# Latent-attention layer and gated-delta layer, each followed by a convolutional FFN

A Trainium2 kernel in Tile, and a series of changes to it. Each change is traced through the code, then its result is given.

The kernel keeps the activations of 256 positions in SBUF as `h` and streams weights through `raw`, splitting them into `wh` and `wl` so that three matmuls approximate an fp32 product. The gated-delta part runs under a manual schedule: `ORDER` lists the projection groups `q`, `v`, `z` and `o` for eight blocks of four heads, and generators spawned from `Flow` issue the remaining work between those groups. Generators wait for each other with `until` and `mark`, have `Flow` count the four `m` and four `acc` PSUM banks, and pace themselves with `yield`. For each block `gdn_decays` builds the decay factors in `at` and `nl`, `gdn_qk` turns `nl` into a triangular system, `gdn_invert` and `gdn_merge` form its inverse in `ut`, and `gdn_heads` solves with it. Slots and completion waits follow the tile dependencies, so the order in which the generators issue reads and first writes has to be consistent with the number of buffers per tag.

## The inputs

The reference program's inputs, by name, type and shape:

~~~text
x: float32 [1, 256, 2048]
positions: int32 [1, 256]
mla_norm: float32 [1, 2048]
mla_w_in: float32 [1, 2048, 1088]
mla_q_norm: float32 [1, 512]
mla_kv_norm: float32 [1, 512]
mla_w_uq: float32 [1, 512, 3072]
mla_w_ukv: float32 [1, 512, 4096]
mla_w_o: float32 [1, 2048, 2048]
gdn_norm: float32 [1, 2048]
gdn_w_in: float32 [1, 2048, 12352]
gdn_conv_w: float32 [1, 4, 8192]
gdn_a_log: float32 [1, 32]
gdn_dt_bias: float32 [1, 32]
gdn_out_norm: float32 [1, 128]
gdn_w_o: float32 [1, 4096, 2048]
ffn_norm: float32 [2, 2048]
ffn_w_up: float32 [2, 2048, 11264]
ffn_conv_w: float32 [2, 3, 11264]
ffn_conv_b: float32 [2, 11264]
ffn_w_down: float32 [2, 5632, 2048]
final_norm: float32 [2048]
~~~

## The kernel

This version passes the check below. Parts that the changes do not touch are left out, as marked.

~~~python
import math
import numpy as np
import concourse.bacc as _bacc
import concourse.bass as bass
import concourse.tile as tile
from concourse import mybir
from concourse.bass_utils import run_bass_kernel_spmd
F32 = mybir.dt.float32
F32R = mybir.dt.float32r
I32 = mybir.dt.int32
AF = mybir.ActivationFunctionType
ALU = mybir.AluOpType
E = mybir.EngineType
ENGINES = {E.PE, E.Activation, E.DVE, E.Pool, E.SP}
AX = mybir.AxisListType
PSUM = bass.MemoryType.PSUM
DRAM = bass.MemoryType.DRAM
P = 128
T = 256
D = 2048
KD = D // P
EPS = 1e-6
MLA_H = 16
RANK = 512
NOPE = 128
ROPE = 64
QK = NOPE + ROPE
THETA = 10000.0
QKH = 16
VH = 32
KEY = 2048
VAL = 4096
CONV_DIM = 2 * KEY + VAL
DFF = 5632
NFT = 2 * DFF // P
NEG = -3.0e38
WB = 4
ORDER = "q0 v0 q1 z0 v1 q2 z1 v2 q3 o0 z2 v3 o1 q4 z3 v4 q5 o2 z4 v5 q6 o3 q7 z5 v6 o4 v7 z6 o5 z7 o6 o7"
V_MLA = 0
V_GDN = V_MLA + 16
V_FFN = V_GDN + 16
V_FIN = V_FFN + 32
V_QN = V_FIN + 16
V_KVN = V_QN + 4
V_ON = V_KVN + 4
V_FCW = V_ON + 1
V_FCB = V_FCW + 2 * 3 * NFT
V_GCW = V_FCB + 2 * NFT
V_ALOG = V_GCW + 4 * (CONV_DIM // P)
V_DTB = V_ALOG + 1
NV = V_DTB + 1
C_ID = 0
C_TRI = 128
C_REST = 256
C_CMASK = 384
C_FREQ = 512
C_SIGN = 513
C_AB = 514
NCONST = 515
def shape_consts():
    c = np.zeros((P, NCONST), np.float32)
    i = np.arange(P)
    c[:, C_ID:C_ID + P] = np.eye(P)
    c[:, C_TRI:C_TRI + P] = i[:, None] <= i[None, :]
    c[:, C_REST:C_REST + P] = i[:, None] > i[None, :]
    c[:, C_CMASK:C_CMASK + P] = np.where(i[None, :] <= i[:, None], 0.0, NEG)
    f = THETA ** (-np.arange(0, ROPE, 2, dtype=np.float64) / ROPE)
    c[:, C_FREQ] = f.astype(np.float32)[i % 32]
    c[:, C_SIGN] = np.where((i // 32) % 2 == 0, -1.0, 1.0)
    c[:, C_AB] = np.where(i < 96, -1.0, 1.0)
    return c
def bc(ap, pos, n):
    a = ap.unsqueeze(pos)
    s = list(a.shape)
    s[pos] = n
    return a.broadcast_to(s)
class Flow:
    def __init__(self, trunk):
        self.t = trunk
        self.steps, self.tasks, self.events = [], [], set()
        self.now = 0
        self.used = {"acc": 0, "m": 0}
    def step(self, load, products, opens=False, needs=None):
        self.steps.append([load, products, opens, needs, None])
    def banks(self, n):
        while self.used["m"] + n > 4:
            yield 1
        self.used["m"] += n
    def release(self, n, of="m"):
        self.used[of] -= n
    def mark(self, *e):
        self.events.add(e)
    def until(self, *e):
        while e not in self.events:
            yield 1
    def spawn(self, gen, wait=1):
        self.tasks.append([self.now + wait, gen])
    def run_tasks(self):
        for task in list(self.tasks):
            if task[0] <= self.now:
                r = next(task[1], None)
                if r is None:
                    self.tasks.remove(task)
                else:
                    task[0] = self.now + r
# ... lines 106 to 125 left out
class Trunk:
    def __init__(self, tc, d, pools):
        self.tc, self.nc, self.d = tc, tc.nc, d
        self.cp, self.wp, self.hp, self.sp, self.acc, self.mp, self.dp = pools
        self.uid = 0
    def n(self, s):
        self.uid += 1
        return f"{s}_{self.uid}"
    def misc(self):
        return self.mp.tile([P, 512], F32, tag="m", name=self.n("m"))
    def setup(self):
        nc, cp = self.nc, self.cp
        self.const = cp.tile([P, NCONST], F32, name="const")
        self.vec = cp.tile([P, NV], F32, name="vec")
        self.h = [self.hp.tile([P, 4, T], F32, name=f"h{g}", tag=f"h{g}") for g in range(4)]
# ... lines 141 to 147 left out
        for nm, v in (("d", 1.0 / D), ("r", 1.0 / RANK)):
            t = cp.tile([P, P], F32, name=f"ones_{nm}")
            nc.gpsimd.memset(t, v)
            self.ones[nm] = t
        self.eps = {}
        for i, v in enumerate((EPS,)):
            t = cp.tile([P, 1], F32, name=f"eps{i}")
            nc.gpsimd.memset(t, v)
            self.eps[v] = t
        t = cp.tile([P, 1], F32, name="warm")
        nc.scalar.activation(t, self.eps[EPS], AF.Identity)
        self.x2 = [self.hp.tile([P, 4, 2, T], F32R, name=f"x2{g}", tag=f"x2{g}") for g in range(4)]
    def weights(self, src, shape, views=None, split=None):
        return self.split(self.load(src, shape), split or shape, views)
    def load(self, src, shape):
        raw = self.wp.tile([P] + shape, F32, tag="raw", name=self.n("raw"), bufs=5)
        for part, sv in (src if isinstance(src, list) else [(slice(None), src)]):
            self.nc.sync.dma_start(raw[:, :, part], sv)
        return raw
    def split(self, raw, shape, views=None):
        nc = self.nc
        wh = self.wp.tile([P] + shape, F32R, tag="wh", name=self.n("wh"), bufs=WB)
        wl = self.wp.tile([P] + shape, F32R, tag="wl", name=self.n("wl"), bufs=WB)
        for dst, of in views or ((lambda t: t, lambda t: t),):
            nc.scalar.activation(dst(wh), of(raw), AF.Copy)
            nc.vector.tensor_tensor(dst(wl), of(raw), dst(wh).bitcast(F32), ALU.subtract)
        return wh, wl
    def chunk(self, w, r0, c0, nk=2, cols=512, views=None):
        return self.weights(w[r0:r0 + nk * P, c0:c0 + cols].rearrange("(k p) m -> p k m", p=P), [nk, cols], views)
    def mm3(self, ps, ws, xs, start, stop):
        wh, wl = ws
        xh, xl = xs
        mm = self.nc.tensor.matmul
        mm(ps, wh, xh, start=start, stop=False, skip_group_check=True)
        mm(ps, wh, xl, start=False, stop=False, skip_group_check=True)
        mm(ps, wl, xh, start=False, stop=stop, skip_group_check=True)
    def banks(self):
        return [self.acc.tile([P, 512], F32, tag="acc", name=self.n("acc")) for _ in range(2)]
    def columns(self, ps, wt, k0, first, last, xs, nk=2):
        wh, wl = wt
        for k in range(nk):
            xh, xl = xs(k0 + k)
            for n in range(4):
                c = slice(n * P, n * P + P)
                self.mm3(ps[n // 2][:, (n % 2) * T:(n % 2) * T + T],
                         (wh[:, k, c], wl[:, k, c]), (xh, xl),
                         first and k == 0 and n % 2 == 0, last and k == nk - 1)
    def wide(self, w, r0, c0, nk, x2, ps=None, last=True):
        mm = self.nc.tensor.matmul
        first = ps is None
        if first:
            ps = [(self.acc if n % 2 else self.mp).tile([P, 512], F32, tag="acc" if n % 2 else "m",
# ... lines 200 to 211 left out
    def x_of(self, k):
        x = self.x2[k // 4][:, k % 4]
        return x[:, 0, :], x[:, 1, :]
    def group_d(self, w, c0, before=None):
        ps = self.banks()
        self.rows(ps, w, 0, c0, KD, self.x_of, before=before)
        return ps
    def rows(self, ps, w, r0, c0, nk, xs, first=True, last=True, before=None):
        for k in range(0, nk, 2):
            if before:
                before(k)
            self.columns(ps, self.chunk(w, r0 + k * P, c0), k, first and k == 0, last and k == nk - 2, xs)
    def norm_begin(self):
        self.sq = self.sp.tile([P, T], F32, tag="sqacc", name=self.n("sqacc"))
    def split_scaled(self, hi, lo, src, w0, tiles):
        nc = self.nc
        for n in tiles:
            nc.scalar.activation(hi[:, n, :], src[:, n, :], AF.Identity, scale=self.vec[:, w0 + n:w0 + n + 1])
        for n in tiles:
            nc.vector.scalar_tensor_tensor(lo[:, n, :], src[:, n, :], self.vec[:, w0 + n:w0 + n + 1],
                                           hi[:, n, :].bitcast(F32), ALU.mult, ALU.subtract)
    def sumsq(self, dst, src, first):
        nc = self.nc
        s = self.sp.tile([P, 4, T], F32, tag="sq4", name=self.n("sq4"))
        nc.gpsimd.tensor_tensor(s, src, src, ALU.mult)
        nc.gpsimd.tensor_tensor(s[:, 0:2, :], s[:, 0:2, :], s[:, 2:4, :], ALU.add)
        if first:
            nc.gpsimd.tensor_tensor(dst, s[:, 0, :], s[:, 1, :], ALU.add)
        else:
            nc.gpsimd.tensor_tensor(s[:, 0, :], s[:, 0, :], s[:, 1, :], ALU.add)
            nc.gpsimd.tensor_tensor(dst, dst, s[:, 0, :], ALU.add)
    def norm_group(self, g, w0):
        self.split_scaled(self.x2[g][:, :, 0, :], self.x2[g][:, :, 1, :], self.h[g], w0 + 4 * g, range(4))
        self.sumsq(self.sq, self.h[g], g == 0)
    def rsqrt(self, dst, sq, ones, eps):
        n = sq.free_size()
        ps = self.misc()
        self.nc.tensor.matmul(ps[:, :n], self.ones[ones], sq, start=True, stop=True)
        self.nc.scalar.activation(dst, ps[:, :n], AF.Sqrt, bias=self.eps[eps])
        self.nc.vector.reciprocal(dst, dst)
    def norm_end(self):
        if self.sq is None:
            return
        self.rstd = self.sp.tile([P, T], F32, tag="rstd", name=self.n("rstd"), bufs=2)
        self.rsqrt(self.rstd, self.sq, "d", EPS)
        self.sq = None
    def residual(self, g, ps):
        for b in range(2):
            hv = self.h[g][:, 2 * b:2 * b + 2, :]
            self.nc.vector.tensor_tensor(hv, ps[b].rearrange("p (n t) -> p n t", t=T), hv, ALU.add)
    def rope_tables(self, pool):
        nc, c = self.nc, self.const
        pi = self.sp.tile([P, T], I32, tag="ropet", name="pos_i", bufs=2)
        nc.gpsimd.dma_start(pi, self.d["positions"].broadcast_to([P, T]))
        a = self.sp.tile([P, T], F32, tag="ropes", name="ang", bufs=2)
        k = self.sp.tile([P, T], F32, tag="ropet", name="angk", bufs=2)
# ... lines 268 to 281 left out
        self.cos = pool.tile([P, T], F32, name="cos")
        self.sin = pool.tile([P, T], F32, name="sin")
# ... lines 284 to 289 left out
    def rope(self, dst, x):
        nc = self.nc
        s = self.sp.tile([P, T], F32, tag="ropes", name=self.n("ropes"), bufs=2)
        t = self.sp.tile([P, T], F32, tag="ropet", name=self.n("ropet"), bufs=2)
        for a, b in ((0, 1), (1, 0), (2, 3), (3, 2)):
            nc.scalar.activation(s[32 * a:32 * a + 32, :], x[32 * b:32 * b + 32, :], AF.Copy)
        nc.vector.tensor_tensor(t, x, self.cos, ALU.mult)
        nc.gpsimd.tensor_tensor(s, s, self.sin, ALU.mult)
        nc.gpsimd.tensor_tensor(dst, t, s, ALU.add)
    def latent(self, ps, w0, nm):
        nc = self.nc
        c = self.mla.tile([P, 4, T], F32, tag="lat", name=f"lat_{nm}")
        hi = self.mla.tile([P, 4, T], F32R, name=f"lath_{nm}")
        lo = self.mla.tile([P, 4, T], F32R, name=f"latl_{nm}")
# ... lines 304 to 306 left out
        s = self.mla.tile([P, T], F32, tag="latsq", name=self.n("latsq"))
        self.sumsq(s, c, True)
        r = self.mla.tile([P, T], F32, tag="latr", name=self.n("latr"))
        self.rsqrt(r, s, "r", EPS)
        nc.vector.tensor_tensor(c, c, bc(r, 1, 4), ALU.mult)
        self.split_scaled(hi, lo, c, w0, range(4))
        return lambda k: (hi[:, k, :], lo[:, k, :])
    def mla_q(self, b, pr):
        w = self.d["mla_w_uq"]
# ... lines 316 to 347 left out
    def attention(self, b):
# ... lines 349 to 354 left out
        s0 = self.mla.tile([P, 4, P], F32, tag="s0", name=f"s0_{b}")
        s1 = self.mla.tile([P, 4, T], F32, tag="s1", name=f"s1_{b}")
        def score(dst, hh, qs, ke):
            mm(dst, qn[:, hh, qs], kn[:, hh, 0:ke], start=True, stop=False)
            mm(dst, qr[:, hh // 2, qs], kr[:, hh % 2, 0:ke], start=False, stop=True)
# ... lines 360 to 370 left out
        st = self.mla.tile([P, 2, 4], F32, tag="smax", name=f"smax_{b}")
        z = self.mla.tile([P, 2, 4], F32, tag="ssum", name=f"ssum_{b}")
# ... lines 373 to 380 left out
        pt = self.mla.tile([P, 4, 3, P], F32, tag="pt", name=f"pt_{b}")
# ... lines 382 to 386 left out
        oh = self.mla.tile([P, 4, T], F32R, tag="oh", name=f"oh_{b}", bufs=2)
        ol = self.mla.tile([P, 4, T], F32R, tag="ol", name=f"ol_{b}", bufs=2)
# ... lines 389 to 399 left out
    def mla_out(self, b, o, final):
        for g in range(4):
            ps = self.banks()
            self.rows(ps, self.d["mla_w_o"], b * 512, g * 512, 4, o)
            self.residual(g, ps)
            if final is not None:
                self.norm_group(g, final)
    def mla_layer(self, pool):
# ... lines 408 to 410 left out
        def arrive(k):
            g, n = k // 4, k % 4
            self.load_x(g, n)
            self.split_scaled(self.x2[g][:, :, 0, :], self.x2[g][:, :, 1, :], self.h[g], V_MLA + 4 * g, range(n, n + 2))
            if n == 2:
                self.sumsq(self.sq, self.h[g], g == 0)
# ... lines 417 to 431 left out
        krx = pool.tile([P, T], F32, name="krx")
        krr = pool.tile([P, T], F32, name="krr")
        self.kr = pool.tile([P, 2, T], F32, name="kr")
        nc.gpsimd.memset(self.kr, 0.0)
        nc.vector.tensor_tensor(krx, ps[:, 0:T], self.rstd, ALU.mult)
        self.rope(krr, krx)
        for e in range(2):
            nc.gpsimd.tensor_copy(self.kr[64 * e:64 * e + 64, e, :], krr[64 * e:64 * e + 64, :])
        for nm, shape in (("qn", [4, T]), ("qr", [2, T]), ("kn", [4, T]), ("v", [2, 4, P])):
            setattr(self, nm, [pool.tile([P] + shape, F32, name=f"{nm}{i}") for i in range(2)])
        def heads(b):
            for pr in range(2):
                self.mla_q(b, pr)
            for pr in range(2):
                self.mla_kv(b, pr)
# ... lines 447 to 449 left out
        for b in range(4):
            if b < 3:
                heads(b + 1)
                o2 = self.attention(b + 1)
            self.mla_out(b, o, V_FFN if b == 3 else None)
            if b < 3:
                o = o2
    def ffn_conv(self, layer, ps, tile0):
        nc = self.nc
        u = self.ffn.tile([P, 4, T + 2], F32, tag="u", name=self.n("u"), bufs=2)
        self.norm_end()
        c = self.ffn.tile([P, 4, T], F32, tag="conv", name=self.n("conv"), bufs=4)
        nc.gpsimd.memset(u[:, :, 0:2], 0.0)
        for n in range(4):
            nc.scalar.activation(u[:, n, 2:], ps[n][:, T:], AF.Copy)
            nc.vector.tensor_tensor(u[:, n, 2:], ps[n][:, 0:T], u[:, n, 2:], ALU.add)
        nc.gpsimd.tensor_tensor(u[:, :, 2:], u[:, :, 2:], bc(self.rstd, 1, 4), ALU.mult)
        for n in range(4):
            w = lambda i: self.vec[:, V_FCW + (layer * 3 + i) * NFT + tile0 + n:][:, 0:1]
# ... lines 469 to 473 left out
    def ffn_pair(self, layer, j):
        nc = self.nc
        w = self.d["ffn_w_up"][layer]
        x2 = lambda k: self.x2[k // 4][:, k % 4]
        g = self.ffn_conv(layer, self.wide(w, 0, j * 512, KD, x2), 4 * j)
        nc.scalar.activation(g, g, AF.Silu)
        u = self.ffn_conv(layer, self.wide(w, 0, DFF + j * 512, KD, x2), DFF // P + 4 * j)
        nc.vector.tensor_tensor(u, u, g, ALU.mult)
        a = self.ffn.tile([P, 4, 2, T], F32R, tag="a", name=self.n("a"), bufs=6)
        nc.scalar.activation(a[:, :, 0, :], u, AF.Copy)
        nc.vector.tensor_tensor(a[:, :, 1, :], u, a[:, :, 0, :].bitcast(F32), ALU.subtract)
        return a
# ... lines 486 to 497 left out
    def ffn_layer(self, layer, pool, final):
        self.ffn = pool
        self.ffn_down(layer, 0, [self.ffn_pair(layer, j) for j in range(5)], None)
        acts = [self.ffn_pair(layer, j) for j in range(5, 11)]
        self.norm_begin()
        self.ffn_down(layer, 5, acts, final)
    def gdn_norms(self, sq):
# ... lines 505 to 516 left out
        self.f.release(1)
        self.f.mark("rstd")
    def gdn_gates(self, ps):
        nc = self.nc
        yield from self.f.until("rstd")
        yield 1
        tl = lambda i: self.sp.tile([P, T], F32, tag=("ropes", "ropet")[i % 2], name=f"gate{i}", bufs=2)
# ... lines 524 to 531 left out
        al = self.g.tile([P, 1], F32, name="al")
# ... lines 533 to 549 left out
        gt = self.g.tile([P, 2, 64], F32, name="gt")
# ... lines 551 to 561 left out
        row = self.sp.tile([VH, T], F32, tag="ropes", name="grow", bufs=2)
# ... lines 563 to 571 left out
        v.tensor_copy(self.cneg[:, 1, :], ps[:, 64:64 + VH])
        nc.gpsimd.dma_start(self.grow, row)
        self.f.release(1)
        self.f.mark("gates")
    def gdn_conv(self, ps, tiles, nm, after):
        nc = self.nc
        yield from self.f.until("rstd")
        while not self.us:
            yield 1
        u = self.us.pop(0)
        for b in range(2):
            nc.vector.tensor_tensor(u[:, 2 * b:2 * b + 2, 3:], ps[b].rearrange("p (n t) -> p n t", t=T),
                                    bc(self.rstd, 1, 2), ALU.mult)
        self.f.release(2, "acc")
        yield 1
        yield from self.f.until(*after)
        dst = self.g.tile([P, 4, T], F32, tag=nm, name=self.n(nm))
        for n in range(4):
            w = lambda i: self.vec[:, V_GCW + i * (CONV_DIM // P) + tiles[n]:][:, 0:1]
            nc.scalar.activation(dst[:, n, :], u[:, n, 3:T + 3], AF.Identity, scale=w(3))
            for i in (2, 1, 0):
                nc.vector.scalar_tensor_tensor(dst[:, n, :], u[:, n, i:T + i], w(i), dst[:, n, :], ALU.mult, ALU.add)
            yield 1
        self.us.append(u)
        yield 1
        nc.scalar.activation(dst, dst, AF.Silu)
        yield 1
        return dst
    def gdn_decays(self, b):
        nc = self.nc
        at = self.g.tile([P, 4, 3, P], F32, tag="at", name=f"at_{b}", bufs=3)
        nl = self.g.tile([P, 4, 2, P], F32, tag="nl", name=f"nl_{b}", bufs=2)
        self.at[b], self.nl[b] = at, nl
        src = self.grow[4 * b:4 * b + 4, :].partition_broadcast(P)
        nc.sync.dma_start(at[:, :, 0:2, :].rearrange("p h c i -> p h (c i)"), src)
        nc.sync.dma_start(at[:, :, 2, :], src[:, :, P:T])
        nc.sync.dma_start(nl.rearrange("p h c i -> p h (c i)"), src)
        yield 2
        for c in (0, 2):
            nc.gpsimd.affine_select(at[:, :, c, :], at[:, :, c, :], pattern=[[0, 4], [1, P]], base=0,
                                    channel_multiplier=-1, compare_op=ALU.is_ge, fill=-1.0e30)
        nc.gpsimd.affine_select(nl, nl, pattern=[[0, 4], [0, 2], [-1, P]], base=0,
                                channel_multiplier=1, compare_op=ALU.is_gt, fill=1.0e30)
        self.decays_done += 1
        yield 2
        for h in range(4):
            for c in range(3):
                nc.scalar.activation(at[:, h, c, :], at[:, h, c, :], AF.Exp, bias=self.cneg[:, c, 4 * b + h:4 * b + h + 1])
            for c in range(2):
                nc.scalar.activation(nl[:, h, c, :], nl[:, h, c, :], AF.Exp, bias=self.cb[:, c, 4 * b + h:4 * b + h + 1],
                                     scale=-1.0)
            if h == 1:
                yield 1
        yield 1
        self.f.mark("dec", b)
    def gdn_qk(self, b, ps):
        nc = self.nc
        mm = nc.tensor.matmul
        qk = yield from self.gdn_conv(ps, [2 * b, 2 * b + 1, QKH + 2 * b, QKH + 2 * b + 1], "qk", ("kk", b - 1))
        yield from self.f.until("dec", b)
        yield from self.f.until("r", b - 2)
        at, nl = self.at[b], self.nl[b]
        hs4 = slice(4 * b, 4 * b + 4)
        p21 = self.g.tile([P, 4, P], F32, tag="p21", name=f"p21_{b}", bufs=2)
        sm = self.g.tile([P, 4, 2, 2], F32, tag="sm", name=f"sm_{b}", bufs=2)
        bk = self.g.tile([P, 2, 2, 4], F32, tag="bk", name=f"bk_{b}", bufs=2)
        dk, dq, rk2, rk = (sm[:, i].rearrange("p e c -> p (e c)") for i in range(4))
        self.p21[b], self.bk[b], self.eq[b] = p21, bk, sm[:, 1]
        def grams(e):
            q, k = qk[:, e, :], qk[:, 2 + e, :]
            kk, kq = self.misc(), self.misc()
            for ps, m in ((kk, k), (kq, q)):
                mm(ps[:, 0:T], k[:, 0:P], m, start=True, stop=True)
                mm(ps[:, T:T + P], k[:, P:T], m[:, P:T], start=True, stop=True)
            for c, ps in enumerate((kk, kq)):
                mm(ps[:, 3 * P:4 * P], q[:, c * P:c * P + P], q[:, c * P:c * P + P], start=True, stop=True)
            return kk, kq
        def norms(e, kk, kq):
            hs, es = slice(2 * e, 2 * e + 2), slice(2 * e, 2 * e + 2)
            junk = self.g.tile([P, P], F32, tag="junk", name=f"junk_{b}_{e}")
            for dst, ps, c in ((dk[:, 2 * e:], kk, 0), (dk[:, 2 * e + 1:], kk, 2), (dq[:, 2 * e:], kk, 3),
                               (dq[:, 2 * e + 1:], kq, 3)):
                nc.vector.scalar_tensor_tensor(junk, ps[:, c * P:c * P + P], 1.0, self.ident, ALU.mult, ALU.mult,
                                               accum_out=dst[:, 0:1])
            nc.vector.tensor_scalar(rk2[:, es], dk[:, es], -1.0, -1e-6, ALU.mult, ALU.add)
            nc.vector.reciprocal(rk2[:, es], rk2[:, es])
            for c in range(2):
                nc.vector.scalar_tensor_tensor(nl[:, hs, c, :], bc(kk[:, 2 * c * P:2 * c * P + P], 1, 2),
                                               rk2[:, 2 * e + c:2 * e + c + 1], nl[:, hs, c, :], ALU.mult, ALU.mult)
        def weigh(e, kk, kq):
            hs = slice(2 * e, 2 * e + 2)
            nc.vector.tensor_tensor(p21[:, hs, :], bc(kk[:, P:2 * P], 1, 2), at[:, hs, 1, :], ALU.mult)
            nc.vector.tensor_tensor(at[:, hs].rearrange("p h c i -> p h (c i)"), bc(kq[:, 0:3 * P], 1, 2),
                                    at[:, hs].rearrange("p h c i -> p h (c i)"), ALU.mult)
        yield from self.f.banks(2)
        ps = grams(0)
# ... lines 668 to 671 left out
        yield from self.f.banks(2)
        ps = grams(1)
        yield 1
        norms(1, *ps)
        self.f.mark("sys", b)
        weigh(1, *ps)
        self.f.release(2)
        yield 1
        nc.scalar.activation(rk, rk2, AF.Sqrt, scale=-1.0)
        yield 1
        for i, r in ((0, 3), (1, 2)):
            nc.vector.tensor_tensor(bk[:, i].rearrange("p c (e h) -> p c e h", h=2),
                                    self.beta[:, :, hs4].rearrange("p c (e h) -> p c e h", h=2),
                                    bc(sm[:, r].rearrange("p e c -> p c e"), 3, 2), ALU.mult)
        nc.vector.tensor_scalar(dq, dq, 128 * EPS, 128 * EPS * 1e-6, ALU.mult, ALU.add)
        self.f.mark("kk", b)
    def gdn_decay_line(self):
        yield from self.f.until("gates")
        for b in range(VH // 4):
            yield from self.f.until("o", b - 3)
            yield from self.f.until("merge", b - 2)
            yield 1
            yield from self.gdn_decays(b)
    def gdn_inverse_line(self):
        for b in range(VH // 4):
            yield from self.f.until("sys", b)
            yield 1
            yield from self.gdn_invert(b)
            yield 2
            self.f.mark("inv", b)
    def gdn_invert(self, b):
        nc = self.nc
        e = nc.gpsimd
        nl = self.nl[b]
        n = self.decays_done
        dr = [self.dp.tile([4, 8, 32, 32], F32, tag=f"inv{i}", name=f"inv{i}_{b}", bufs=2) for i in range(2)]
        t = self.sp.tile([32, 32, 32], F32, tag="sq4", name=f"ti_{b}")
        tmp = self.g.tile([32, 256], F32, tag="tmp", name=f"tmp_{b}")
        for a in range(4):
            s = slice(32 * a, 32 * a + 32)
            nc.sync.dma_start(dr[0][a].rearrange("s i j -> i s j"), nl[s, :, :, s].rearrange("p h c j -> p (h c) j"))
        nc.sync.dma_start(t, dr[0].rearrange("a s i j -> (a s) i j"))
        e.memset(t.rearrange("p i j -> p (i j)")[:, 0:1024:33], 1.0)
        for i in range(1, 31):
            m = 31 - i
            tv = tmp[:, 0:m * i].rearrange("p (r c) -> p r c", c=i)
            e.tensor_tensor(tv, t[:, i + 1:, i:i + 1].broadcast_to([32, m, i]),
                            t[:, i:i + 1, 0:i].broadcast_to([32, m, i]), ALU.mult)
            e.tensor_tensor(t[:, i + 1:, 0:i], t[:, i + 1:, 0:i], tv, ALU.add)
            if i in (8, 16):
                yield 6
        e.dma_start(dr[1].rearrange("a s i j -> (a s) i j"), t)
        yield 6 + self.decays_done - n
        yield from self.f.until("merge", b - 1)
        for a in range(4):
            nc.sync.dma_start(self.tl[32 * a:32 * a + 32, :, 32 * (a % 2):32 * (a % 2) + 32], dr[1][a].rearrange("s i j -> i s j"))
    def gdn_merge(self, b):
        nc = self.nc
        mm = nc.tensor.matmul
        ut, tl = self.ut, self.tl
        nl = self.nl[b].rearrange("p h c j -> p (h c) j")
        quad = [slice(32 * a, 32 * a + 32) for a in range(4)]
        for a, c in enumerate(quad):
            nc.vector.transpose(ut[c, :, c], tl[c, :, quad[a % 2]])
        yield 1
        y = self.g.tile([P, 8, 64], F32, tag="x1", name=f"y_{b}")
        yield from self.f.banks(1)
        p1 = self.misc()
        for lo in (0, 64):
            a, c = slice(lo, lo + 32), slice(lo + 32, lo + 64)
            for s in range(8):
                mm(p1[a, s * 32:s * 32 + 32], nl[c, s, a], ut[c, s, c], start=True, stop=True)
        yield 1
        for lo in (0, 64):
            a = slice(lo, lo + 32)
            nc.vector.tensor_copy(y[a, :, 0:32], p1[a, 0:256].rearrange("p (s j) -> p s j", j=32))
        self.f.release(1)
        yield 1
        yield from self.f.banks(1)
        p2 = self.misc()
        for lo in (0, 64):
            a = slice(lo, lo + 32)
            for s in range(8):
                mm(p2[a, s * 32:s * 32 + 32], tl[a, s, 0:32], y[a, s, 0:32], start=True, stop=True)
        yield 1
        for lo in (0, 64):
            a, c = slice(lo, lo + 32), slice(lo + 32, lo + 64)
            nc.vector.tensor_copy(ut[a, :, c], p2[a, 0:256].rearrange("p (s j) -> p s j", j=32))
        self.f.release(1)
        nc.vector.transpose(tl[quad[1], :, quad[0]], ut[quad[0], :, quad[1]])
        yield 1
        yield from self.f.banks(1)
        p4 = self.misc()
        lo, hi = slice(0, 64), slice(64, P)
        v = lambda ps: ps[lo, :].rearrange("p (s j) -> p s j", j=64)
        for s in range(8):
            mm(v(p4)[:, s, :], nl[hi, s, lo], ut[hi, s, hi], start=True, stop=True)
        yield 1
        nc.vector.tensor_copy(y[lo], v(p4))
        self.f.release(1)
        yield 1
        yield from self.f.banks(1)
        p5 = self.misc()
        for s in range(8):
            mm(v(p5)[:, s, :], tl[lo, s, :], y[lo, s, :], start=True, stop=True)
        self.f.mark("merge", b)
        yield 1
        nc.vector.tensor_copy(ut[lo, :, hi], v(p5))
        self.f.release(1)
        yield 1
    def gdn_heads(self, b):
        nc = self.nc
        mm = nc.tensor.matmul
        f = self.f
        yield from f.until("inv", b)
        yield 1
        yield from f.until("solved", b - 1)
        yield from self.gdn_merge(b)
        yield from f.until("x", b)
        yield 1
        x, at = self.x[b], self.at[b]
        hv = lambda ps: ps.rearrange("p (h c) -> p h c", c=P)
        def solve(t):
            ps = self.misc()
            for h in range(4):
                mm(hv(ps)[:, h, :], self.ut[:, 2 * h + t, :], x[:, t, h, :], start=True, stop=True)
            return ps
        yield from f.banks(1)
        ps = solve(0)
        yield 1
        nc.scalar.activation(x[:, 0], hv(ps), AF.Copy)
        f.release(1)
        yield 1
        yield from f.banks(1)
        ps = self.misc()
        for h in range(4):
            mm(hv(ps)[:, h, :], self.p21[b][:, h, :], x[:, 0, h, :], start=True, stop=True)
        yield 1
        t = self.g.tile([P, 4, P], F32, tag="x1", name=f"x1_{b}")
# ... lines 811 to 815 left out
        ps = solve(1)
        f.mark("solved", b)
        yield 1
        nc.scalar.activation(x[:, 1], hv(ps), AF.Copy)
# ... lines 820 to 823 left out
        s = self.g.tile([P, 2, 4], F32, tag="os", name=f"os_{b}")
        r = self.g.tile([P, 2, 4], F32, tag="or", name=f"or_{b}")
        yield from f.banks(2)
        pss = [self.misc() for _ in range(2)]
        for t in range(2):
            for h in range(4):
                o = pss[t][:, h * P:h * P + P]
                mm(o, at[:, h, t, :], x[:, 0, h, :], start=True, stop=t == 0, skip_group_check=True)
                if t:
                    mm(o, at[:, h, 2, :], x[:, 1, h, :], start=False, stop=True, skip_group_check=True)
        f.mark("o", b)
        yield 1
        junk = self.g.tile([P, P], F32, tag="osq", name=f"osq_{b}")
        for t in range(2):
            for h in range(4):
                nc.scalar.activation(junk, pss[t][:, h * P:h * P + P], AF.Square, accum_out=s[:, t, h:h + 1])
        yield 1
        for t in range(2):
            nc.vector.scalar_tensor_tensor(r[:, t, :].rearrange("p (e h) -> p e h", h=2),
                                           s[:, t, :].rearrange("p (e h) -> p e h", h=2), 1.0 / 128,
                                           bc(self.eq[b][:, :, t], 2, 2), ALU.mult, ALU.add)
        nc.scalar.activation(r, r, AF.Sqrt)
        f.mark("r", b)
        yield 1
        nc.vector.reciprocal(r, r)
        yield from f.until("z", b)
        z = self.z[b]
        for t in range(2):
            for h in range(4):
                nc.vector.scalar_tensor_tensor(z[:, t, h, :], pss[t][:, h * P:h * P + P], r[:, t, h:h + 1], z[:, t, h, :],
                                               ALU.mult, ALU.mult)
            f.release(1)
            if t == 0:
                yield 1
        yield 1
        yield from f.until("out", b - 2)
        oh = self.g.tile([P, 4, T], F32R, tag="oh", name=f"gh_{b}", bufs=2)
        ol = self.g.tile([P, 4, T], F32R, tag="ol", name=f"gl_{b}", bufs=2)
        w = self.vec[:, V_ON:V_ON + 1]
        for pr in range(2):
            yield from f.banks(1)
            ps = self.misc()
# ... lines 866 to 875 left out
        self.go[b] = oh, ol
        f.mark("y", b)
    def gdn_v(self, b, ps):
        nc = self.nc
        f = self.f
        vt = yield from self.gdn_conv(ps, [2 * QKH + 4 * b + n for n in range(4)], "vt", ("x", b - 1))
        yield from f.until("kk", b)
        yield from f.until("o", b - 2)
        x = self.g.tile([P, 2, 4, P], F32, tag="x", name=f"x_{b}", bufs=2)
        self.x[b] = x
        for t in range(2):
# ... lines 887 to 893 left out
            f.release(1)
        f.mark("x", b)
    def gdn_z(self, b, ps):
        yield from self.f.until("y", b - 1)
        z = self.g.tile([P, 2, 4, P], F32, tag="z", name=f"z_{b}")
        for t in range(2):
            self.nc.scalar.activation(z[:, t].rearrange("p h c -> p (h c)"), ps[t], AF.Silu, scale=self.rcol[:, t:t + 1])
        self.z[b] = z
        self.f.release(2, "acc")
        self.f.mark("z", b)
        return
        yield
    def gdn_residual(self, g, ps, final):
        self.residual(g, ps)
        self.f.release(2, "acc")
        if final is not None:
            if g == 0:
                self.norm_begin()
            self.norm_group(g, final)
        return
        yield
    def gdn_layer(self, pool):
        nc = self.nc
        mm = nc.tensor.matmul
        self.g = pool
        self.decays_done = 0
        self.us = [pool.tile([P, 4, T + 3], F32, name=f"us{i}") for i in range(2)]
        for u in self.us:
            nc.gpsimd.memset(u[:, :, 0:3], 0.0)
        self.ut = pool.tile([P, 8, P], F32, name="ut")
        self.tl = pool.tile([P, 8, 64], F32, name="tl")
        for t in (self.ut, self.tl):
            nc.gpsimd.memset(t, 0.0)
        self.rcol = pool.tile([P, 2], F32, name="rcol")
        self.beta = pool.tile([P, 2, VH], F32, name="beta")
        self.cneg = pool.tile([P, 3, VH], F32, name="cneg")
        self.cb = pool.tile([P, 2, VH], F32, name="cb")
        self.grow = self.dp.tile([VH, T], F32, name="grow_dram")
        self.rstd = self.sp.tile([P, T], F32, tag="rstd", name="rstd_gdn", bufs=2)
        nb = VH // 4
        for nm in ("at", "nl", "p21", "bk", "eq", "x", "z", "go", "z_end"):
            setattr(self, nm, {})
        f = self.f = Flow(self)
        for e in ("kk", "x", "o", "merge", "solved", "r", "y", "out"):
            f.mark(e, -1)
            f.mark(e, -2)
            f.mark(e, -3)
        sq, self.sq = self.sq, None
        w_in, w_o = self.d["gdn_w_in"], self.d["gdn_w_o"]
        rows = lambda w, r, n, c0, c: w[r * P:r * P + n * P, c0:c0 + c].rearrange("(k p) m -> p k m", p=P)
        def products(n, k, xs, start, stop):
            def go(wh, wl):
                if start:
                    n["ps"] = self.banks()
                self.columns(n["ps"], (wh, wl), k, start, stop, xs)
                if stop:
                    f.spawn(n["end"](n["ps"]))
            return go
        def qk(b):
            n = {"end": lambda ps: self.gdn_qk(b, ps)}
            for k in range(0, KD, 2):
                def load(k=k):
                    r = rows(w_in, k, 2, 0, 2 * KEY)
                    return self.load([(slice(i * 256, i * 256 + 256), r[:, :, i * KEY + b * 256:i * KEY + b * 256 + 256])
                                      for i in range(2)], [2, 512])
                f.step(load, products(n, k, self.x_of, k == 0, k == KD - 2), k == 0)
                if b == 0 and k >= KD - 6 and k < KD - 2:
                    gates((k - KD + 6) * 4)
        gate = {}
        def gates(k0):
            def go(wh, wl):
                if k0 == 0:
                    f.used["m"] += 1
                    gate["ps"] = self.misc()
                for k in range(8):
                    self.mm3(gate["ps"][:, 0:T], (wh[:, k, :], wl[:, k, :]), self.x_of(k0 + k), k0 + k == 0, k0 + k == KD - 1)
                if k0:
                    f.spawn(self.gdn_gates(gate["ps"]))
            f.step(lambda: self.load(rows(w_in, k0, 8, CONV_DIM + VAL - 64, P), [8, P]), go)
        def v(b):
            n = {"end": lambda ps: self.gdn_v(b, ps)}
            for k in range(0, KD, 2):
                f.step(lambda k=k: self.load(rows(w_in, k, 2, 2 * KEY + b * 512, 512), [2, 512]),
                       products(n, k, self.x_of, k == 0, k == KD - 2), k == 0)
        def z(b):
            n = {}
            for k in range(0, KD, 2):
                def go(wh, wl, k=k):
                    if k == 0:
                        n["ps"] = self.banks()
                    ps = n["ps"]
                    for kk in range(2):
                        xh, xl = self.x_of(k + kk)
                        for t in range(2):
                            s = slice(t * P, t * P + P)
                            mm(ps[t], xh[:, s], wh[:, kk, :], start=k + kk == 0, stop=False)
                            mm(ps[t], xh[:, s], wl[:, kk, :], start=False, stop=False)
                            mm(ps[t], xl[:, s], wh[:, kk, :], start=False, stop=k + kk == KD - 1)
                    if k == KD - 2:
                        f.spawn(self.gdn_z(b, ps))
                f.step(lambda k=k: self.load(rows(w_in, k, 2, CONV_DIM + b * 512, 512), [2, 512]), go, k == 0)
            self.z_end[b] = len(f.steps)
        def out(b):
            xs = lambda k: (self.go[b][0][:, k, :], self.go[b][1][:, k, :])
            for g in range(4):
                n = {"end": lambda ps, g=g: self.gdn_residual(g, ps, V_FFN + 16 if b == nb - 1 else None)}
                for k in (0, 2):
                    def go(wh, wl, k=k, g=g, n=n):
                        products(n, k, xs, k == 0, k == 2)(wh, wl)
                        if g == 3 and k == 2:
                            f.mark("out", b)
                    f.step(lambda k=k, g=g: self.load(rows(w_o, 4 * b + k, 2, g * 512, 512), [2, 512]), go, k == 0, ("y", b))
        for part in ORDER.split():
            {"q": qk, "v": v, "z": z, "o": out}[part[0]](int(part[1]))
        f.spawn(self.gdn_norms(sq), 0)
# ... lines 1009 to 1013 left out
    def final_group(self, g):
        nc = self.nc
        if g == 0:
            self.y = [self.hp.tile([P, 4, T], F32, name=f"y{i}", tag=f"x2{i}") for i in range(4)]
            self.last_sq = self.sp.tile([P, 4, T], F32, tag="sq4", name="last_sq")
            self.r_last = self.sp.tile([P, 2], F32, tag="rlast", name="rlast")
# ... lines 1020 to 1028 left out
    def finish(self):
# ... lines 1030 to 1042 left out
        rc = self.sp.tile([P, T], F32, tag="rstd", name="rstd_last", bufs=2)
        nc.scalar.activation(rc, rs, AF.Copy)
        for n in (0, 2):
            y = self.y[0][:, n:n + 2, :]
            nc.gpsimd.tensor_tensor(y, y, bc(rc, 1, 2), ALU.mult)
            self.store(n, y)
        for g in (1, 2):
# ... lines 1050 to 1059 left out
    def store(self, n, src):
        r = n * P
        self.nc.sync.dma_start(self.d["out"][r:r + src.shape[1] * P, :].rearrange("(c p) t -> p c t", p=P), src)
def body(tc, d):
    from contextlib import ExitStack
    with ExitStack() as es:
        pool = lambda name, bufs=1, **kw: es.enter_context(tc.tile_pool(name=name, bufs=bufs, **kw))
        pools = (pool("cp"), pool("wp"), pool("hp"), pool("sp"), pool("acc", 4, space=PSUM),
                 pool("mp", 4, space=PSUM), pool("dp", 1, space=DRAM))
        t = Trunk(tc, d, pools)
        t.setup()
        with tc.tile_pool(name="mla", bufs=1) as mp:
            t.mla_layer(mp)
        with tc.tile_pool(name="ffn0", bufs=1) as fp:
            t.ffn_layer(0, fp, lambda g: t.norm_group(g, V_GDN))
        with tc.tile_pool(name="gdn", bufs=1) as gp:
            with tc.manual_schedule(engines=ENGINES):
                t.gdn_layer(gp)
        with tc.tile_pool(name="ffn1", bufs=1) as fp:
            t.ffn_layer(1, fp, t.final_group)
            t.finish()
def layout(a):
    f = lambda v: np.asarray(v)
    row = lambda v, at: np.concatenate([np.zeros((1, at), np.float32), f(v).reshape(1, -1),
                                        np.zeros((1, P - at - f(v).size), np.float32)], 1)
    rows = [f(a[k]).reshape(-1, P) for k in ("mla_norm", "gdn_norm", "ffn_norm", "final_norm", "mla_q_norm",
                                             "mla_kv_norm", "gdn_out_norm", "ffn_conv_w", "ffn_conv_b", "gdn_conv_w")]
# ... lines 1087 to 1098 left out
def kernel(**inputs):
    ins = layout(inputs)
    nc = _bacc.Bacc("TRN2", target_bir_lowering=False, num_devices=1)
    d = {k: nc.dram_tensor(f"in_{k}_dram", v.shape, mybir.dt.from_np(v.dtype), kind="ExternalInput").ap()
         for k, v in ins.items()}
    d["out"] = nc.dram_tensor("out_0_dram", (D, T), F32, kind="ExternalOutput").ap()
    with tile.TileContext(nc, schedule_with_timeline_sim=True) as tc:
        body(tc, d)
    r = run_bass_kernel_spmd(nc, [{f"in_{k}_dram": v for k, v in ins.items()}], core_ids=[0])
    return np.ascontiguousarray(r.results[0]["out_0_dram"].T)[None]
~~~

## The check

Each version is built for the chip and then run in the instruction-level simulator with its race detector on. The run must end, and the outputs must be finite and agree with the reference within bounds. A version can fail by a data race (a PSUM bank conflict among them), a semaphore race, a deadlock, NaN or inf, wrong values, a read of memory that it has not written, or a refusal by the build. The simulator fills memory that was never written with NaN and refuses most reads of bytes that still belong to an earlier tile. Tile gives a tile its slot at its first write; tiles of one tag take their slots in the order in which the code first writes them, while other ready work may be reordered; a deadlock over slots is found when the kernel is built.

## Change 1, to the kernel above

~~~diff
--- before.py
+++ after.py
@@ -744,7 +744,7 @@
         yield 1
         for lo in (0, 64):
             a = slice(lo, lo + 32)
-            nc.vector.tensor_copy(y[a, :, 0:32], p1[a, 0:256].rearrange("p (s j) -> p s j", j=32))
+            nc.vector.tensor_scalar(y[a, :, 0:32], p1[a, 0:256].rearrange("p (s j) -> p s j", j=32), -1.0, None, ALU.mult)
         self.f.release(1)
         yield 1
         yield from self.f.banks(1)
@@ -767,7 +767,7 @@
         for s in range(8):
             mm(v(p4)[:, s, :], nl[hi, s, lo], ut[hi, s, hi], start=True, stop=True)
         yield 1
-        nc.vector.tensor_copy(y[lo], v(p4))
+        nc.vector.tensor_scalar(y[lo], v(p4), -1.0, None, ALU.mult)
         self.f.release(1)
         yield 1
         yield from self.f.banks(1)
@@ -785,7 +785,6 @@
         f = self.f
         yield from f.until("inv", b)
         yield 1
-        yield from f.until("solved", b - 1)
         yield from self.gdn_merge(b)
         yield from f.until("x", b)
         yield 1
~~~

The change multiplies the two PSUM results copied into `y` in `gdn_merge` by -1.0 and removes the wait on `("solved", b - 1)` ahead of `gdn_merge(b)` in `gdn_heads`. Two things are to be checked: whether the blocks merged into `ut` have the sign of the inverse, given the sign `nl` takes from `rk2`, and whether `solve` for `b - 1` reads `ut` before `gdn_merge(b)` rewrites it.

`rk2` is set to `-dk - 1e-6` and inverted, so it is negative, and `norms` multiplies it into `nl`. Thus `nl` holds N, the negated strictly lower matrix, and the inverse wanted is that of I - N. `gdn_invert` agrees: it adds `t[:, i + 1:, i:i + 1]` times row `i`, which yields that inverse for each 32x32 diagonal block. Joining two blocks X11 and X22 needs the corner +X22 N21 X11. `p1` forms N21^T X22^T and `p2` puts X11^T in front, so the plain copy was already right. The first -1.0 negates every 32-wide corner, and the second negates the 64-wide corner formed from `p4`.

`solve(1)` of `b - 1` is the last reader of `ut`, and ("solved", b - 1) is marked behind it. The wait that remains, ("inv", b), rests on ("merge", b - 1), marked before `solve(0)` of `b - 1`, so the diff also gives up that order. The sign is met first: block 0 already solves with a matrix that is not the inverse, and finite but wrong values reach the output.

Verdict: it gives wrong values.

Result: the version gave wrong values.

~~~text
output 0 (1, 256, 2048): relative error 7.044e-02 (under 2e-2 is asked for); farthest at (0, 164, 1471): 5.751173496246338 for 1.0011464357376099
~~~

## Change 2, to the kernel above

~~~diff
--- before.py
+++ after.py
@@ -35,7 +35,7 @@
 NFT = 2 * DFF // P
 NEG = -3.0e38
 WB = 4
-ORDER = "q0 v0 q1 z0 v1 q2 z1 v2 q3 o0 z2 v3 o1 q4 z3 v4 q5 o2 z4 v5 q6 o3 q7 z5 v6 o4 v7 z6 o5 z7 o6 o7"
+ORDER = "q0 v0 q1 z0 v1 q2 z1 v2 q3 o0 z2 v3 o1 q4 z3 v4 o2 q5 z4 v5 q6 o3 z5 q7 v6 o4 z6 v7 o5 z7 o6 o7"
 V_MLA = 0
 V_GDN = V_MLA + 16
 V_FFN = V_GDN + 16
@@ -620,9 +620,15 @@
             for c in range(2):
                 nc.scalar.activation(nl[:, h, c, :], nl[:, h, c, :], AF.Exp, bias=self.cb[:, c, 4 * b + h:4 * b + h + 1],
                                      scale=-1.0)
-            if h == 1:
+            if h % 2:
                 yield 1
-        yield 1
+        for c in (0, 2):
+            nc.gpsimd.affine_select(at[:, :, c, :], at[:, :, c, :], pattern=[[0, 4], [1, P]], base=0,
+                                    channel_multiplier=-1, compare_op=ALU.is_ge, fill=0.0)
+        nc.gpsimd.affine_select(nl, nl, pattern=[[0, 4], [0, 2], [-1, P]], base=0,
+                                channel_multiplier=1, compare_op=ALU.is_gt, fill=0.0)
+        self.decays_done += 1
+        yield 2
         self.f.mark("dec", b)
     def gdn_qk(self, b, ps):
         nc = self.nc
~~~

The change reorders the later parts of `ORDER` and adds to `gdn_decays` a second set of `affine_select` calls with fill 0.0 after the exponentials, with its own `decays_done` increment and yields. Two things are to be checked: whether every step in the new `ORDER` can obtain its events and `acc` banks, and whether the yield computed from `decays_done` in `gdn_invert` keeps `dr[1]` and `tl` correctly ordered.

Four `acc` slots hold two groups. A `q` or `v` group returns its pair in `gdn_conv` once it has one of the two `us` buffers; the order among `q` and `v` parts is unchanged. A `z` group returns its pair after ("y", b - 1), and an `o` group needs ("y", b). Of the moved parts, `o2` needs `q2`, `v2`, `z2` and `o0`; `z5` needs `q4`, `v4`, `z4` and `o2`; `z6` needs `q5`, `v5`, `z5` and `o3`. All stand earlier in the new `ORDER`, so no wait points forward.

`decays_done` now rises by two per block, so `yield 6 + self.decays_done - n` only lengthens a pause. Behind it, `until("merge", b - 1)` still follows the `p5` products, the last readers of `tl`, and ("inv", b) is marked after the four DMAs into `tl`. The reads of `dr[1]` are issued behind its write, and the tile dependency adds the completion wait that the Trainium skill's page "DMA: Bandwidth & Descriptors" demands. The added masks write 0.0 where `Exp` of a filled entry already gave 0.

Verdict: it passes the check.

Result: the version passed the check.

## Change 3, to the kernel above

~~~diff
--- before.py
+++ after.py
@@ -688,8 +688,7 @@
     def gdn_decay_line(self):
         yield from self.f.until("gates")
         for b in range(VH // 4):
-            yield from self.f.until("o", b - 3)
-            yield from self.f.until("merge", b - 2)
+            yield from self.f.until("o", b - 2)
             yield 1
             yield from self.gdn_decays(b)
     def gdn_inverse_line(self):
~~~

The change makes `gdn_decay_line` wait on `("o", b - 2)` in place of `("o", b - 3)` and `("merge", b - 2)`. Two things are to be checked: whether `("o", b - 2)` is marked only after the last reads of `nl` for `b - 2`, and whether `("o", b - 2)` can always be reached without `("dec", b)`.

`nl` has two slots, so `nl` of `b` takes that of `b - 2`. Its last readers are the `p4` matmuls in `gdn_merge(b - 2)`, issued before ("merge", b - 2) is marked; `gdn_heads` finishes `gdn_merge` before it issues the `pss` products and marks ("o", b - 2). The new event therefore includes the removed merge event. `at` has three slots, and `at` of `b` takes that of `b - 3`, last read ahead of ("o", b - 3). `gdn_decay_line` is one generator, and its pass for `b - 1` already waited on that event.

Ahead of ("o", b - 2), `gdn_heads` waits on `inv` and `x` of `b - 2` and `solved` of `b - 3`. `inv` needs `sys` of `b - 2` and `merge` of `b - 3`; `x` needs `kk` of `b - 2` and `o` of `b - 4`; `sys` and `kk` need `dec` of `b - 2` and `r` of `b - 4`. No index exceeds `b - 2`. While `gdn_qk(b)` waits for ("dec", b) it has returned its `us` buffer and `acc` pair and taken no `m` bank. Blocks 0 and 1 use preset marks.

Verdict: it passes the check.

Result: the version passed the check.

## Change 4, on top of change 3

~~~diff
--- before.py
+++ after.py
@@ -35,7 +35,7 @@
 NFT = 2 * DFF // P
 NEG = -3.0e38
 WB = 4
-ORDER = "q0 v0 q1 z0 v1 q2 z1 v2 q3 o0 z2 v3 o1 q4 z3 v4 q5 o2 z4 v5 q6 o3 q7 z5 v6 o4 v7 z6 o5 z7 o6 o7"
+ORDER = "q0 v0 q1 z0 v1 q2 z1 v2 q3 o0 z2 v3 o1 q4 z3 v4 o2 q5 z4 v5 q6 o3 z5 q7 v6 o4 z6 v7 o5 z7 o6 o7"
 V_MLA = 0
 V_GDN = V_MLA + 16
 V_FFN = V_GDN + 16
@@ -599,7 +599,7 @@
         return dst
     def gdn_decays(self, b):
         nc = self.nc
-        at = self.g.tile([P, 4, 3, P], F32, tag="at", name=f"at_{b}", bufs=3)
+        at = self.g.tile([P, 4, 3, P], F32, tag="at", name=f"at_{b}", bufs=2)
         nl = self.g.tile([P, 4, 2, P], F32, tag="nl", name=f"nl_{b}", bufs=2)
         self.at[b], self.nl[b] = at, nl
         src = self.grow[4 * b:4 * b + 4, :].partition_broadcast(P)
@@ -607,29 +607,27 @@
         nc.sync.dma_start(at[:, :, 2, :], src[:, :, P:T])
         nc.sync.dma_start(nl.rearrange("p h c i -> p h (c i)"), src)
         yield 2
-        for c in (0, 2):
-            nc.gpsimd.affine_select(at[:, :, c, :], at[:, :, c, :], pattern=[[0, 4], [1, P]], base=0,
-                                    channel_multiplier=-1, compare_op=ALU.is_ge, fill=-1.0e30)
-        nc.gpsimd.affine_select(nl, nl, pattern=[[0, 4], [0, 2], [-1, P]], base=0,
-                                channel_multiplier=1, compare_op=ALU.is_gt, fill=1.0e30)
-        self.decays_done += 1
-        yield 2
         for h in range(4):
             for c in range(3):
                 nc.scalar.activation(at[:, h, c, :], at[:, h, c, :], AF.Exp, bias=self.cneg[:, c, 4 * b + h:4 * b + h + 1])
             for c in range(2):
                 nc.scalar.activation(nl[:, h, c, :], nl[:, h, c, :], AF.Exp, bias=self.cb[:, c, 4 * b + h:4 * b + h + 1],
                                      scale=-1.0)
-            if h == 1:
+            if h % 2:
                 yield 1
-        yield 1
+        for c in (0, 2):
+            nc.gpsimd.affine_select(at[:, :, c, :], at[:, :, c, :], pattern=[[0, 4], [1, P]], base=0,
+                                    channel_multiplier=-1, compare_op=ALU.is_ge, fill=0.0)
+        nc.gpsimd.affine_select(nl, nl, pattern=[[0, 4], [0, 2], [-1, P]], base=0,
+                                channel_multiplier=1, compare_op=ALU.is_gt, fill=0.0)
+        self.decays_done += 1
+        yield 2
         self.f.mark("dec", b)
     def gdn_qk(self, b, ps):
         nc = self.nc
         mm = nc.tensor.matmul
         qk = yield from self.gdn_conv(ps, [2 * b, 2 * b + 1, QKH + 2 * b, QKH + 2 * b + 1], "qk", ("kk", b - 1))
         yield from self.f.until("dec", b)
-        yield from self.f.until("r", b - 2)
         at, nl = self.at[b], self.nl[b]
         hs4 = slice(4 * b, 4 * b + 4)
         p21 = self.g.tile([P, 4, P], F32, tag="p21", name=f"p21_{b}", bufs=2)
@@ -704,7 +702,7 @@
         nl = self.nl[b]
         n = self.decays_done
         dr = [self.dp.tile([4, 8, 32, 32], F32, tag=f"inv{i}", name=f"inv{i}_{b}", bufs=2) for i in range(2)]
-        t = self.sp.tile([32, 32, 32], F32, tag="sq4", name=f"ti_{b}")
+        t = self.g.tile([32, 32, 32], F32, tag="ti", name=f"ti_{b}")
         tmp = self.g.tile([32, 256], F32, tag="tmp", name=f"tmp_{b}")
         for a in range(4):
             s = slice(32 * a, 32 * a + 32)
@@ -733,7 +731,7 @@
         for a, c in enumerate(quad):
             nc.vector.transpose(ut[c, :, c], tl[c, :, quad[a % 2]])
         yield 1
-        y = self.g.tile([P, 8, 64], F32, tag="x1", name=f"y_{b}")
+        y = self.g.tile([P, 8, 64], F32, tag="y", name=f"y_{b}")
         yield from self.f.banks(1)
         p1 = self.misc()
         for lo in (0, 64):
@@ -842,7 +840,6 @@
                                            s[:, t, :].rearrange("p (e h) -> p e h", h=2), 1.0 / 128,
                                            bc(self.eq[b][:, :, t], 2, 2), ALU.mult, ALU.add)
         nc.scalar.activation(r, r, AF.Sqrt)
-        f.mark("r", b)
         yield 1
         nc.vector.reciprocal(r, r)
         yield from f.until("z", b)
@@ -933,10 +930,9 @@
         for nm in ("at", "nl", "p21", "bk", "eq", "x", "z", "go", "z_end"):
             setattr(self, nm, {})
         f = self.f = Flow(self)
-        for e in ("kk", "x", "o", "merge", "solved", "r", "y", "out"):
+        for e in ("kk", "x", "o", "merge", "solved", "y", "out"):
             f.mark(e, -1)
             f.mark(e, -2)
-            f.mark(e, -3)
         sq, self.sq = self.sq, None
         w_in, w_o = self.d["gdn_w_in"], self.d["gdn_w_o"]
         rows = lambda w, r, n, c0, c: w[r * P:r * P + n * P, c0:c0 + c].rearrange("(k p) m -> p k m", p=P)
~~~

The change reorders `ORDER`, masks `at` and `nl` only after `Exp`, gives `at` two buffers, moves `ti` and `y` to their own tags, and drops the `"r"` event and the -3 marks. Two things are to be checked: whether `affine_select` leaves `at` and `nl` finite after the unmasked `Exp`, and whether `gdn_heads` reads `eq[b - 2]` before `gdn_qk(b)` first writes `sm`.

The `Exp` on `at[:, h, c, :]` adds `cneg` of partition p to the `grow` value of column i, a difference of cumulative log decays. For `c` 0 and 2 the mask keeps i >= p, where a decay factor does not exceed 1 and the exponent is not positive. For i < p the same difference is positive and sums up to 127 steps; fp32 `exp` ends at 88.7, passed once those steps average 0.70. Only the -1.0e30 fill ahead of `Exp` kept these entries from it, and that fill is gone. The `Exp` calls of block 0 write inf into `at` before any `affine_select` is issued. The 0.0 fill would replace those entries before `gdn_qk` reads them, but the simulator refuses the non-finite result of `Exp` itself.

The read of `eq[b - 2]` follows the mark of ("o", b - 2) by two yields, with no event or bank between. `gdn_decay_line` waits for that same mark, then yields 1, 2, 1, 1 and 2 before ("dec", b), and `norms` writes `sm` behind that. This order holds, so the version fails at `Exp`.

Verdict: it produces NaN or inf.

Result: the version produced NaN or inf.

~~~text
NonfiniteError: dt.float32@at_0_10697_set:[[1536, 128], [1, 128]]_acted has 2232 nonfinite elements, 13.623046875%
~~~
